# A change to a kernel

A Trainium2 kernel in Tile. Each change is traced through the code before it is run; then its result is given, and at the end why.

## The inputs

From the reference program:

~~~python
D_MODEL = 1024
BATCH = 1
SEQ = 512
DEPTH = 2
N_A = DEPTH // 2
N_B = DEPTH - N_A
HG_HEADS = 8
HG_EXPAND = 128
HG_FDIM = HG_HEADS * HG_EXPAND
HG_HEAD_V = D_MODEL // HG_HEADS
HG_CHUNK = 64
DA_HEADS = 8
DA_HEAD_DIM = D_MODEL // (2 * DA_HEADS)
DA_V_DIM = 2 * DA_HEAD_DIM
DA_QDIM = DA_HEADS * 2 * DA_HEAD_DIM
DA_VDIM_TOTAL = DA_HEADS * DA_V_DIM
Q_BLOCK = 128
REL_BUCKETS = 32
REL_MAX_DIST = 128
D_FF = 2816
CONV_W = 3
EPS = 1e-6
kernel_name = 'yoco_hgrn2_diffattn_convffn'
_drawn_inputs = setup_inputs
def setup_inputs(seed: int = 0) -> dict:
    key = jax.random.key(seed)
    ks = jax.random.split(key, 22)
    def nrm(k, shape, scale):
        return jax.random.normal(k, shape, jnp.float32) * scale
    def gain(k, shape):
        return 1.0 + nrm(k, shape, 0.02)
    D = D_MODEL
    return {
        'x': nrm(ks[0], (BATCH, SEQ, D), 1.0),
        'a_w_in': nrm(ks[1], (N_A, D, 3 * HG_FDIM + HG_HEADS * HG_HEAD_V), D ** -0.5),
        'a_w_out': nrm(ks[2], (N_A, HG_HEADS * HG_HEAD_V, D), (HG_HEADS * HG_HEAD_V) ** -0.5),
        'a_gnorm': gain(ks[3], (N_A, HG_HEADS * HG_HEAD_V)),
        'a_lb_logits': nrm(ks[4], (N_A + 1, HG_FDIM), 0.5),
        'b_w_q': nrm(ks[5], (N_B, D, DA_QDIM), D ** -0.5),
        'b_w_o': nrm(ks[6], (N_B, DA_VDIM_TOTAL, D), DA_VDIM_TOTAL ** -0.5),
        'b_lam_q1': nrm(ks[7], (N_B, DA_HEAD_DIM), 0.1),
        'b_lam_k1': nrm(ks[8], (N_B, DA_HEAD_DIM), 0.1),
        'b_lam_q2': nrm(ks[9], (N_B, DA_HEAD_DIM), 0.1),
        'b_lam_k2': nrm(ks[10], (N_B, DA_HEAD_DIM), 0.1),
        'b_subln': gain(ks[11], (N_B, DA_V_DIM)),
        'kv_norm': gain(ks[12], (D,)),
        'kv_w': nrm(ks[13], (D, DA_QDIM + DA_VDIM_TOTAL), D ** -0.5),
        'rel_table': nrm(ks[14], (REL_BUCKETS, DA_HEADS), 0.5),
        'norm_mix': gain(ks[15], (DEPTH, D)),
        'norm_ffn': gain(ks[16], (DEPTH, D)),
        'ffn_w_up': nrm(ks[17], (DEPTH, D, 2 * D_FF), D ** -0.5),
        'ffn_conv_w': nrm(ks[18], (DEPTH, CONV_W, 2 * D_FF), CONV_W ** -0.5),
        'ffn_conv_b': nrm(ks[19], (DEPTH, 2 * D_FF), 0.02),
        'ffn_w_down': nrm(ks[20], (DEPTH, D_FF, D), D_FF ** -0.5),
        'final_norm': gain(ks[21], (D,)),
    }
def setup_inputs(seed=0):
    import zlib
    import numpy as np
    out = dict(_drawn_inputs(seed))
    spreads = {}
    factors = {'a_gnorm': 4.178,
     'b_lam_k1': 24.272,
     'b_lam_q2': 21.912,
     'b_lam_k2': 33.955,
     'b_subln': 24.53,
     'kv_norm': 4.083,
     'norm_ffn': 2.907,
     'final_norm': 7.537,
     'b_lam_q1': 8.0,
     'ffn_conv_b': 2.777}
    for name, (base, spread) in spreads.items():
        noise = np.random.default_rng([zlib.crc32(name.encode()), seed]).standard_normal(out[name].shape)
        drawn = base * np.exp(spread * noise) if base else spread * noise
        out[name] = __import__('jax').numpy.asarray(drawn.astype(out[name].dtype))
    for name, factor in factors.items():
        out[name] = (out[name] * factor).astype(out[name].dtype)
    return out
~~~

## The kernel

This version passes the check below. Parts that the changes do not touch are left out, as marked.

~~~python
import math
from contextlib import ExitStack
import numpy as np
import concourse.bass as bass
import concourse.tile as tile
from concourse import mybir
from concourse._compat import with_exitstack
F32 = mybir.dt.float32
F32R = mybir.dt.float32r
I32 = mybir.dt.int32
AF = mybir.ActivationFunctionType
ALU = mybir.AluOpType
AX = mybir.AxisListType
PSUM = bass.MemoryType.PSUM
P = 128
T = 512
D = 1024
KD = D // P
NH = 8
# ... lines 20 to 25 stand in the diff
    def enter(self, ctx):
        tc = self.tc
        self.cp = ctx.enter_context(tc.tile_pool(name="const", bufs=1))
        self.wp = ctx.enter_context(tc.tile_pool(name="weights", bufs=3))
# ... lines 30 to 36 stand in the diff
            self.nc.sync.dma_start(t, src)
        return t
    def split(self, x, hi, lo, gain=None):
        nc = self.nc
        if gain is None:
            nc.scalar.copy(hi, x)
            nc.vector.tensor_tensor(lo, x, hi.bitcast(F32), ALU.subtract)
        else:
            nc.scalar.activation(hi, x, AF.Identity, scale=gain)
            nc.vector.scalar_tensor_tensor(lo, x, gain, hi.bitcast(F32), ALU.mult, ALU.subtract)
    def x_split(self, n, g, pool=None):
        pool = pool or self.xp
        g = None if g is None else self.gain(g, n)
        hi = pool.tile([P, T], F32R, tag="xs", name=f"xh{n}", bufs=2 * KD)
        lo = pool.tile([P, T], F32R, tag="xs", name=f"xl{n}", bufs=2 * KD)
        self.split(self.x[n], hi, lo, g)
        return hi, lo
# ... lines 54 to 59 stand in the diff
            self.split(st[:, :width], hi[:, :width], lo[:, :width])
        else:
            for k in range(width // cols):
                c = slice(k * cols, (k + 1) * cols)
                self.split(st[:, c], hi[:, c], lo[:, c], self.gain(gain, k0 + k))
        return hi, lo
    def mm3(self, out, s, m, start, stop):
        mm = self.nc.tensor.matmul
# ... lines 68 to 75 stand in the diff
            j = k - w[2] if len(w) > 2 else k
            c = slice(j * P, (j + 1) * P)
            self.mm3(ps, (hi[:, c], lo[:, c]), xs[k], k == first, k == last)
    def proj_first(self, items, xs, last=KD - 1):
        for ps, w in items:
# ... lines 81 to 86 stand in the diff
            nc.scalar.activation(acc, x, AF.Square)
        else:
            sq = self.sp.tile([P, T], F32, tag="sq", name="sq", bufs=2)
            nc.scalar.activation(sq, x, AF.Square)
            nc.vector.tensor_tensor(acc, acc, sq, ALU.add)
    def rsqrt(self, ms, name):
        v, sp = self.nc.vector, self.sp
        def tmp(dt=F32):
            return sp.tile([P, 4], dt, tag="rs", name=f"rs_{name}", bufs=6)
        i, j = tmp(I32), tmp(I32)
        v.tensor_scalar(i, ms.bitcast(I32), 1, None, ALU.logical_shift_right)
        v.tensor_scalar(j, i, -1.0, float(0x5F3759DF), ALU.mult, ALU.add)
        r = j.bitcast(F32)
        for _ in range(3):
            t, u, rn = tmp(), tmp(), tmp()
            v.scalar_tensor_tensor(t, r, -0.5, ms, ALU.mult, ALU.mult)
            v.tensor_tensor(u, t, r, ALU.mult)
            v.scalar_tensor_tensor(rn, u, 1.5, r, ALU.add, ALU.mult)
            r = rn
# ... lines 106 to 112 stand in the diff
        nc.vector.tensor_scalar(ms, ss[:, 0:4], 1.0 / n, EPS, ALU.mult, ALU.add)
        rc = sp.tile([P, 4], F32, tag="rcol", name=f"rcol_{name}")
        nc.vector.tensor_copy(rc, self.rsqrt(ms, name))
# ... lines 116 to 149 stand in the diff
            om = hp.tile([P, NH], F32, tag="om", name="om")
            s.activation(lb, dl, AF.Sigmoid)
            s.activation(om, dl, AF.Sigmoid, scale=-1.0)
# ... lines 153 to 156 left out
            oacc = hp.tile([P, T], F32, tag="oacc", name="oacc")
            ys = [(hp.tile([P, T], F32R, tag=f"yh{h}", name=f"yh{h}"),
                   hp.tile([P, T], F32R, tag=f"yl{h}", name=f"yl{h}")) for h in range(NH)]
            def big(tag, name, bufs):
# ... lines 161 to 174 stand in the diff
                        c = slice((k % 4) * 256, (k % 4) * 256 + 256)
                        self.mm3(ps[:, :256], (xs[k][0][:, tk], xs[k][1][:, tk]), (hi[:, c], lo[:, c]),
                                 k == 0, k == KD - 1)
                    s.activation(vt[:, j], ps[:, :256], AF.Identity, scale=rc[:, j:j + 1])
                return vt
            def prep(h, f_ps, q_ps):
                tmp = lambda nm: big("tmp", nm, 4)
                fe = tmp("fe")
                v.tensor_tensor(fe, f_ps, rb, ALU.mult)
                sf, sn = tmp("sf"), tmp("sn")
                s.activation(sf, fe, AF.Sigmoid)
                s.activation(sn, fe, AF.Sigmoid, scale=-1.0)
# ... lines 187 to 193 stand in the diff
                s.activation(sq, qe, AF.Sigmoid)
                r1 = hp.tile([P, 10, P], F32, tag="r1", name="r1", bufs=2)
# ... lines 196 to 202 left out
                v.tensor_tensor(r1[:, 8], r1[:, 9], F4[:, 1], ALU.mult)
                suf = hp.tile([P, 2, P], F32, tag="suf", name="suf")
                tot = hp.tile([P, P], F32, tag="tot", name="tot")
# ... lines 206 to 212 stand in the diff
                v.tensor_tensor(k4v[:, 0:2], kv_[:, 0:2], suf, ALU.mult)
                ks[4] = k4
                r2 = hp.tile([P, 7, 32, 4], F32, tag="r2", name="r2", bufs=1)
# ... lines 216 to 225 left out
                v.tensor_tensor(su2[:, 1], t4[:, 2], t4[:, 3], ALU.mult)
# ... lines 227 to 238 stand in the diff
                    v.tensor_tensor(q16v[:, i_], r2[:, ty], bc4(t4[:, 0]), ALU.mult)
                b, tt = 16, tot16
                while b < 128:
                    n = T // (2 * b)
# ... lines 243 to 249 stand in the diff
                    v.tensor_tensor(half(kn)[:, 0], half(ks[b])[:, 0], bcb(tv[:, 1]), ALU.mult)
# ... lines 251 to 254 left out
                far = hp.tile([P, 3, P], F32, tag="far", name="far")
                q128 = qs[128]
                v.tensor_scalar(far[:, 0], q128[:, 256:384], tt[:, 1:2], None, ALU.mult)
                v.tensor_scalar(far[:, 1], q128[:, 384:512], tt[:, 2:3], None, ALU.mult)
                v.tensor_scalar(far[:, 2], far[:, 1], tt[:, 1:2], None, ALU.mult)
# ... lines 260 to 266 stand in the diff
                    row = slice(32 * g, 32 * g + 32)
                    mm(pa[row, c * P:c * P + 80], ks[1][:, st], r1[:, :, 8 * bk:8 * bk + 8],
# ... lines 269 to 275 stand in the diff
                       qs[16][:, 32 * bk + 16:32 * bk + 32], start=True, stop=True, tile_position=(0, 32 * g))
                for u in range(8):
                    c, g = u // 2, u % 2
                    mm(pb[64 * g:64 * g + 32, 64 + c * 32:96 + c * 32], ks[32][:, 64 * u:64 * u + 32],
                       qs[32][:, 64 * u + 32:64 * u + 64], start=True, stop=True, tile_position=(0, 64 * g))
# ... lines 281 to 287 stand in the diff
                mm(ch(pc, 1), ch(k128, 0), far[:, 0], start=True, stop=True)
                mm(ch(pc, 2), ch(k128, 0), far[:, 2], start=True, stop=True)
# ... lines 290 to 294 left out
                sdv = sdt.rearrange("p c (n i) -> p c i n", i=4)
                mk = self.mask
                p1 = pav[:, :, 0:80].rearrange("p c (y n) -> p c y n", y=10)
                m1 = mk[:, 0:80].rearrange("p (y n) -> p y n", y=10)
# ... lines 299 to 312 stand in the diff
                    row = slice(32 * g, 32 * g + 32)
                    s.copy(sct[row, :, 32 * g:32 * g + 32], sdt[row])
                for g in range(2):
                    row = slice(64 * g, 64 * g + 32)
                    s.copy(sct[row, :, 64 * g + 32:64 * g + 64],
                           pb[row, 64:192].rearrange("p (c o) -> p c o", c=4))
                s.copy(sct[0:64, :, 64:128], pb[0:64, 192:448].rearrange("p (c o) -> p c o", c=4))
# ... lines 320 to 326 stand in the diff
                    n0 = (0, 3, 5)
# ... lines 328 to 330 left out
            def gate(h, g_ps):
                ge, sg = big("tmp", "ge", 4), big("tmp", "sg", 4)
                v.tensor_tensor(ge, g_ps, rb, ALU.mult)
                s.activation(sg, ge, AF.Sigmoid)
# ... lines 335 to 376 stand in the diff
                self.proj(ps, w, ys, range(k0, k0 + wd), 0, kt - 1)
            finish(n, ps)
    def ffn(self, layer, xs, acc, on_tile):
        tc, nc, a = self.tc, self.nc, self.a
# ... lines 381 to 392 stand in the diff
                u = us[count % 3]
# ... lines 394 to 401 left out
            def pair(j, pg, pv):
                cg = conv(pg, j)
                s.activation(cg, cg, AF.Silu)
                cv = conv(pv, KF + j)
# ... lines 406 to 477 stand in the diff
                t = ap.tile([P, T], F32, tag=tag, name=tag)
                v.tensor_tensor(t, ps, by, ALU.mult)
                return t
            def values(qt):
# ... lines 482 to 488 stand in the diff
                        c = slice((k % 4) * 256, (k % 4) * 256 + 256)
                        self.mm3(ps[:, :256], (xkv[k][0][:, tk], xkv[k][1][:, tk]), (hi[:, c], lo[:, c]),
                                 k == 0, k == KD - 1)
                    s.activation(vt[:, j], ps[:, :256], AF.Identity, scale=rc[:, j:j + 1])
# ... lines 493 to 574 stand in the diff
    with ExitStack() as ctx:
# ... lines 576 to 583 stand in the diff
            def on_tile(n):
                if g is not None:
# ... lines 586 to 600 stand in the diff
        t.ffn(0, xs, acc, nxt[2])
        if stop == "x2":
            return dump()
        xs, acc, nxt = nxt[0], nxt[1], stage(4)
# ... lines 605 to 607 left out
        xs, acc, nxt = nxt[0], nxt[1], stage(None)
# ... lines 609 to 619 stand in the diff
    k, n = w.shape
    return np.ascontiguousarray(w.reshape(k // P, P, n // P, P).transpose(2, 1, 0, 3).reshape(n // P, P, k))
# ... lines 622 to 641 left out
    rel = 128 - (np.arange(384) - 127)
# ... lines 643 to 646 left out
    hot = np.zeros((32, 384), np.float32)
# ... lines 648 to 651 left out
    neg = np.broadcast_to(np.where(rel >= 0, 0, -1e30).astype(np.float32), (NH, 384))
    return hot, np.ascontiguousarray(neg)
def pack(i):
    hot, neg = t5_buckets()
# ... lines 656 to 659 left out
    d = {
        "x_t": np.ascontiguousarray(i["x"][0].T).reshape(KD, P, T),
        "w_fqg": fqg,
        "w_i": by_quarter(iv),
# ... lines 664 to 674 stand in the diff
        "w_down": np.stack([by_tile(w) for w in i["ffn_w_down"]]),
# ... lines 676 to 685 stand in the diff
def kernel(**inputs):
# ... lines 687 to 698 left out
~~~

## The check

Each version is built for the chip and then run in the instruction-level simulator with its race detector on. The run must end, and the outputs must be finite and agree with the reference within bounds. A version can fail by a data race, a semaphore race, a deadlock, NaN or inf, wrong values, a read of memory that it has not written, or a refusal by the build. The simulator fills memory that was never written with NaN and refuses most reads of bytes that still belong to an earlier tile. Tile gives a tile its slot at its first write; tiles of one tag take their slots in the order in which the code first writes them, while other ready work may be reordered; a deadlock over slots is found when the kernel is built. The race detector takes semaphore waits and drains, with what follows from them, as order. Queue order serves between TensorE's matmuls and transposes, except in the row-tile case below; on another engine it does not order a compute instruction's write after an earlier compute instruction's read, whatever the distance. It also counts as data races, when nothing orders them, two engines on one PSUM bank and 32-partition quadrant, reads included; two matmuls from different row tiles of one tiling mode into one bank and quadrant; and two Pool instructions in which different Q7 cores both read or both write the same 16 partitions, the cores being counted from each operand's start partition. A wait on an engine's compute instruction covers its earlier compute instructions. Most reads of SBUF or PSUM bytes last written under another tensor's name are refused, padding included.

## Change 1, to the kernel above

~~~diff
--- before.py
+++ after.py
@@ -20,6 +20,7 @@
 DFF = 2816
 KF = DFF // P
 EPS = 1e-6
+KB, QB = 6, 3
 class Trunk:
     def __init__(self, tc, a, o):
         self.tc, self.nc, self.a, self.o = tc, tc.nc, a, o
@@ -30,7 +31,6 @@
         self.xp = ctx.enter_context(tc.tile_pool(name="xsplit", bufs=2 * KD))
         self.sp = ctx.enter_context(tc.tile_pool(name="small", bufs=2))
         self.dp = ctx.enter_context(tc.tile_pool(name="scratch", bufs=1, space=bass.MemoryType.DRAM))
-        self.ps = ctx.enter_context(tc.tile_pool(name="psum", bufs=1, space=PSUM))
     def const(self, shape, name, src=None, dt=F32):
         t = self.cp.tile(shape, dt, tag=name, name=name)
         if src is not None:
@@ -54,6 +54,8 @@
     def weights(self, src, width=1024, gain=None, k0=0, cols=P):
         st = self.wp.tile([P, 1024], F32, tag="wst", name="wst", bufs=3)
         self.nc.sync.dma_start(st[:, :width], src)
+        return self.weight_parts(st, width, gain, k0, cols)
+    def weight_parts(self, st, width=1024, gain=None, k0=0, cols=P):
         hi = self.wp.tile([P, 1024], F32R, tag="whi", name="whi")
         lo = self.wp.tile([P, 1024], F32R, tag="wlo", name="wlo")
         if gain is None:
@@ -68,8 +70,12 @@
         mm(out, s[0], m[0], start=start, stop=False)
         mm(out, s[0], m[1], start=False, stop=False)
         mm(out, s[1], m[0], start=False, stop=stop)
-    def bank(self, tag, bufs):
-        return self.ps.tile([P, T], F32, tag=tag, name=tag, bufs=bufs)
+    def banks(self, ctx, name, **tags):
+        self.ps = ctx.enter_context(self.tc.tile_pool(name=f"ps_{name}", bufs=1, space=PSUM, reuse_waits="tile"))
+        self.tags = tags
+    def bank(self, tag="mm"):
+        n, size = self.tags[tag]
+        return self.ps.tile([P, size * T], F32, tag=tag, name=tag, bufs=n)
     def proj(self, ps, w, xs, ks, first=0, last=KD - 1):
         hi, lo = w[0], w[1]
         for k in ks:
@@ -81,6 +87,10 @@
             self.proj(ps, w, xs, range(last))
         for ps, w in items:
             self.proj(ps, w, xs, [last])
+    def proj_across(self, items, xs):
+        for k in range(KD):
+            for ps, w in items:
+                self.proj(ps, w, xs, [k])
     def sq_add(self, acc, x, first):
         nc = self.nc
         if first:
@@ -106,7 +116,7 @@
         return r
     def rstd(self, acc, name, n=D):
         nc, sp = self.nc, self.sp
-        ss = self.bank("mm", 4)
+        ss = self.bank("mm")
         for c in range(4):
             nc.tensor.matmul(ss[:, c:c + 1], acc[:, c * P:(c + 1) * P], self.ones[:, 0:1], start=True, stop=True)
         ms = sp.tile([P, 4], F32, tag="rms", name=f"rms_{name}")
@@ -116,34 +126,44 @@
         dg = sp.tile([P, 4, P], F32, tag="rdiag", name=f"rdiag_{name}", bufs=1)
         for c in range(4):
             nc.vector.tensor_scalar(dg[:, c], self.ident, rc[:, c:c + 1], None, ALU.mult)
-        rb_ps = self.bank("mm", 4)
+        rb_ps = self.bank("mm")
         nc.tensor.matmul(rb_ps, self.ones, dg.rearrange("p c t -> p (c t)"), start=True, stop=True)
         rb = sp.tile([P, T], F32, tag="rbc", name=f"rbc_{name}")
         nc.scalar.copy(rb, rb_ps)
-        return rb, rc
+        return rb, rc, rb_ps
     def setup(self):
         nc, a = self.nc, self.a
-        self.ident = self.const([P, P], "ident", a["c_ident"])
+        self.gains = self.cp.tile([P, 7, KD], F32, tag="gains", name="gains")
+        nc.scalar.dma_start(self.gains, a["gains"])
+        self.x = [self.const([P, T], f"x{n}") for n in range(KD)]
         self.ones = self.const([P, P], "ones")
         nc.gpsimd.memset(self.ones, 1.0)
-        self.eps = self.const([P, 1], "eps")
-        nc.gpsimd.memset(self.eps, EPS)
-        self.gains = self.const([P, 7, KD], "gains", a["gains"])
-        self.mask = self.const([P, 144], "mask", a["c_mask"], I32)
-        self.lbl = self.const([P, 2, NH], "lbl", a["lb"])
-        self.x = [self.const([P, T], f"x{n}") for n in range(KD)]
-        self.cw = self.const([P, 2, 3, 2 * KF], "cw", a["conv_w"])
-        self.cb = self.const([P, 2, 2 * KF], "cb", a["conv_b"])
-        self.subg = self.const([P, 1], "subg", a["subln"])
-        self.bias_vector()
+    def setup_rest(self):
+        nc, a = self.nc, self.a
+        pk = self.cp.tile([P, 497], F32, tag="pack", name="pack")
+        nc.scalar.dma_start(pk, a["pack"])
+        self.ident = pk[:, 0:128]
+        self.lbl = pk[:, 128:144].rearrange("p (r h) -> p r h", r=2)
+        self.cw = pk[:, 144:408].rearrange("p (l i n) -> p l i n", l=2, i=3)
+        self.cb = pk[:, 408:496].rearrange("p (l n) -> p l n", l=2)
+        self.subg = pk[:, 496:497]
+        self.mask = self.cp.tile([P, 144], I32, tag="mask", name="mask")
+        nc.scalar.dma_start(self.mask, a["c_mask"])
     def gain(self, which, n):
         return self.gains[:, which, n:n + 1]
-    def hgrn(self, xs, acc, on_tile):
+    def hgrn(self, start, xs, acc, on_tile):
         tc, nc, a, sp = self.tc, self.nc, self.a, self.sp
         v, s = nc.vector, nc.scalar
         with ExitStack() as ctx:
             hp = ctx.enter_context(tc.tile_pool(name="hgrn", bufs=1))
-            rb, rc = self.rstd(acc, "n0")
+            self.banks(ctx, "hgrn", mm=(4, 1), at=(4, 1))
+            f_w, q_w = start
+            f_ps, q_ps = self.bank(), self.bank()
+            self.proj_across([(f_ps, f_w), (q_ps, q_w)], xs)
+            self.setup_rest()
+            for n in range(KD):
+                self.sq_add(acc, self.x[n], n == 0)
+            rb, rc, _ = self.rstd(acc, "n0")
             dl = hp.tile([P, NH], F32, tag="dl", name="dl")
             v.tensor_tensor(dl, self.lbl[:, 0], self.lbl[:, 1], ALU.subtract)
             lb = hp.tile([P, NH], F32, tag="lb", name="lb")
@@ -161,14 +181,14 @@
                 return hp.tile([P, T], F32, tag=tag, name=name, bufs=bufs)
             def project(n):
                 w = self.weights(a["w_fqg"][n])
-                ps = self.bank("mm", 4)
+                ps = self.bank("mm")
                 self.proj(ps, w, xs, range(KD))
                 return ps
             def values(qt):
                 ws = [self.weights(a["w_i"][qt, hf]) for hf in range(2)]
                 vt = hp.tile([P, 4, 256], F32, tag="vt", name="vt", bufs=2)
                 for j in range(4):
-                    ps = self.bank("mm", 4)
+                    ps = self.bank("mm")
                     tk = slice(j * P, (j + 1) * P)
                     for k in range(KD):
                         hi, lo = ws[k // 4]
@@ -187,7 +207,7 @@
                 F = big("F", "F", 1)
                 v.tensor_scalar(F, sf, om[:, h:h + 1], lb[:, h:h + 1], ALU.mult, ALU.add)
                 ks = {}
-                ks[1] = big("K", "k1", 5)
+                ks[1] = big("K", "k1", KB)
                 v.tensor_scalar(ks[1], sn, om[:, h:h + 1], None, ALU.mult)
                 qe, sq = tmp("qe"), tmp("sq_")
                 v.tensor_tensor(qe, q_ps, rb, ALU.mult)
@@ -206,7 +226,7 @@
                 v.tensor_tensor(suf[:, 1], F4[:, 2], F4[:, 3], ALU.mult)
                 v.tensor_tensor(suf[:, 0], F4[:, 1], suf[:, 1], ALU.mult)
                 v.tensor_tensor(tot, F4[:, 0], suf[:, 0], ALU.mult)
-                k4 = big("K", "k4", 5)
+                k4 = big("K", "k4", KB)
                 kv_, k4v = by4(ks[1]), by4(k4)
                 s.copy(k4v[:, 3], kv_[:, 3])
                 v.tensor_tensor(k4v[:, 2], kv_[:, 2], F4[:, 3], ALU.mult)
@@ -227,12 +247,12 @@
                 v.tensor_tensor(su2[:, 0], t4[:, 1], su2[:, 1], ALU.mult)
                 v.tensor_tensor(tot16, t4[:, 0], su2[:, 0], ALU.mult)
                 by16 = lambda t: t.rearrange("p (n i o) -> p i n o", i=4, o=4)
-                k16 = big("K", "k16", 5)
+                k16 = big("K", "k16", KB)
                 s.copy(by16(k16)[:, 3], by16(k4)[:, 3])
                 v.tensor_tensor(by16(k16)[:, 2], by16(k4)[:, 2], bc4(t4[:, 3]), ALU.mult)
                 v.tensor_tensor(by16(k16)[:, 0:2], by16(k4)[:, 0:2], bc4(su2), ALU.mult)
                 ks[16] = k16
-                qs = {16: big("Q", "q16", 3)}
+                qs = {16: big("Q", "q16", QB)}
                 q16v = by16(qs[16])
                 s.copy(q16v[:, 0], r2[:, 0])
                 for i_, ty in ((1, 1), (2, 4), (3, 6)):
@@ -243,7 +263,7 @@
                     tv = tt.rearrange("p (n h) -> p h n", h=2)
                     half = lambda t: t.rearrange("p (n h o) -> p h n o", h=2, o=b)
                     bcb = lambda t: t.unsqueeze(2).broadcast_to([P, n, b])
-                    qn, kn = big("Q", f"q{2 * b}", 3), big("K", f"k{2 * b}", 5)
+                    qn, kn = big("Q", f"q{2 * b}", QB), big("K", f"k{2 * b}", KB)
                     s.copy(half(qn)[:, 0], half(qs[b])[:, 0])
                     v.tensor_tensor(half(qn)[:, 1], half(qs[b])[:, 1], bcb(tv[:, 0]), ALU.mult)
                     s.copy(half(kn)[:, 1], half(ks[b])[:, 1])
@@ -260,7 +280,7 @@
                 return r1, r2, qs, ks, far
             def intra(h, vt, r1, r2, qs, ks, far):
                 mm = nc.tensor.matmul
-                pa = self.bank("at", 4)
+                pa = self.bank("at")
                 for bk in range(16):
                     c, g = bk // 4, bk % 4
                     st = slice(32 * bk, 32 * bk + 32)
@@ -269,7 +289,7 @@
                        start=True, stop=True, tile_position=(0, 32 * g))
                     mm(pa[row, c * P + 80:c * P + 128], ks[4][:, st], r2[:, 1:7, 2 * bk:2 * bk + 2, :],
                        start=True, stop=True, tile_position=(0, 32 * g))
-                pb = self.bank("at", 4)
+                pb = self.bank("at")
                 for bk in range(16):
                     c, g = bk // 4, bk % 4
                     mm(pb[32 * g:32 * g + 32, c * 16:c * 16 + 16], ks[16][:, 32 * bk:32 * bk + 32],
@@ -281,7 +301,7 @@
                 for c in range(4):
                     mm(pb[0:64, 192 + c * 64:256 + c * 64], ks[64][:, P * c:P * c + 64],
                        qs[64][:, P * c + 64:P * c + 128], start=True, stop=True, tile_position=(0, 0))
-                pc, pd = self.bank("at", 4), self.bank("at", 4)
+                pc, pd = self.bank("at"), self.bank("at")
                 ch = lambda t, c: t[:, c * P:(c + 1) * P]
                 q128, k128 = qs[128], ks[128]
                 mm(ch(pc, 0), ch(k128, 0), ch(q128, 1), start=True, stop=True)
@@ -299,14 +319,17 @@
                 p2 = pav[:, :, 80:128].rearrange("p c (y n o) -> p c y n o", y=6, o=4)
                 m2 = mk[:, 80:128].rearrange("p (y n o) -> p y n o", y=6, o=4)
                 sd16 = sdt.rearrange("p c (n i o) -> p c i n o", i=4, o=4)
-                for c in range(4):
-                    v.copy_predicated(sdv[:, c], m1[:, 0:4], p1[:, c, 0:4])
-                    v.copy_predicated(sdv[:, c, 1:4], m1[:, 4:9:2], p1[:, c, 4:9:2])
-                    v.copy_predicated(sdv[:, c, 2:4], m1[:, 5:8:2], p1[:, c, 5:8:2])
-                    v.copy_predicated(sdv[:, c, 3], m1[:, 9], p1[:, c, 9])
-                    v.copy_predicated(sd16[:, c, 1:4], m2[:, 0:3], p2[:, c, 0:3])
-                    v.copy_predicated(sd16[:, c, 2:4], m2[:, 3:5], p2[:, c, 3:5])
-                    v.copy_predicated(sd16[:, c, 3], m2[:, 5], p2[:, c, 5])
+                def put(dst, m, src):
+                    m = m.unsqueeze(1).broadcast_to([P, 4] + list(m.shape)[1:])
+                    v.copy_predicated(dst, m, src)
+                put(sdv[:, :, 0:4], m1[:, 0:4], p1[:, :, 0:4])
+                put(sdv[:, :, 1:4], m1[:, 4:9:2], p1[:, :, 4:9:2])
+                put(sdv[:, :, 2:4], m1[:, 5:8:2], p1[:, :, 5:8:2])
+                put(sdv[:, :, 3], m1[:, 9], p1[:, :, 9])
+                for n in range(2):
+                    put(sd16[:, :, 1:4, n], m2[:, 0:3, n], p2[:, :, 0:3, n])
+                    put(sd16[:, :, 2:4, n], m2[:, 3:5, n], p2[:, :, 3:5, n])
+                    put(sd16[:, :, 3, n], m2[:, 5, n], p2[:, :, 5, n])
                 m16 = mk[:, 128:144].unsqueeze(1).broadcast_to([P, 4, 16])
                 v.copy_predicated(sdt[:, :, 16:32], m16, pb[:, 0:64].rearrange("p (c o) -> p c o", c=4))
                 for g in range(4):
@@ -320,7 +343,7 @@
                 sco = hp.tile([P, 6, P], F32, tag="sco", name="sco")
                 v.tensor_copy(sco[:, 0:4], pc.rearrange("p (c o) -> p c o", c=4))
                 s.copy(sco[:, 4:6], pd[:, 0:256].rearrange("p (c o) -> p c o", c=2))
-                po = self.bank("at", 4)
+                po = self.bank("at")
                 vh = lambda j: vt[:, j, (h % 2) * P:(h % 2 + 1) * P]
                 for j in range(4):
                     mm(ch(po, j), vh(j), sct[:, j], start=True, stop=(j == 0))
@@ -335,42 +358,58 @@
                 gg = big("gg", "gg", 2)
                 v.tensor_tensor(gg, ge, sg, ALU.mult)
                 return gg
-            def readout(h, po, gg):
+            def keep(h, po):
+                o = big("o", "o", 2)
+                self.sq_add(oacc, po, h == 0)
+                s.copy(o, po)
+                return o
+            def readout(h, o, gg):
                 y = big("tmp", "y", 4)
-                self.sq_add(oacc, po, h == 0)
-                v.scalar_tensor_tensor(y, po, self.gain(6, h), gg, ALU.mult, ALU.mult)
+                v.scalar_tensor_tensor(y, o, self.gain(6, h), gg, ALU.mult, ALU.mult)
                 self.split(y, *ys[h])
+            vt, pr, o = {}, {}, {}
             for h in range(NH):
-                f_ps = project(3 * h)
-                q_ps = project(3 * h + 1)
-                pr = prep(h, f_ps, q_ps)
+                if h:
+                    f_ps, q_ps = project(3 * h), project(3 * h + 1)
+                pr[h] = prep(h, f_ps, q_ps)
                 if h % 2 == 0:
-                    vt = values(h // 2)
-                g_ps = project(3 * h + 2)
-                gg = gate(h, g_ps)
-                po = intra(h, vt, *pr)
-                readout(h, po, gg)
-            rb2, _ = self.rstd(oacc, "o")
+                    vt[h // 2] = values(h // 2)
+                if h:
+                    o[h - 1] = keep(h - 1, intra(h - 1, vt[(h - 1) // 2], *pr.pop(h - 1)))
+                if h > 1:
+                    readout(h - 2, o[h - 2], gate(h - 2, project(3 * h - 4)))
+                if h == 2:
+                    self.bias_vector()
+            gg = [gate(h, project(3 * h + 2)) for h in (NH - 2, NH - 1)]
+            readout(NH - 2, o[NH - 2], gg[0])
+            o[NH - 1] = keep(NH - 1, intra(NH - 1, vt[3], *pr.pop(NH - 1)))
+            readout(NH - 1, o[NH - 1], gg[1])
+            memo = []
+            def rb2():
+                if not memo:
+                    memo.append(self.rstd(oacc, "o")[0])
+                return memo[0]
             self.residual(a["w_ao"], ys, KD, on_tile, rb2, True)
-    def residual(self, w_src, ys, kt, on_tile, rb=None, late=False):
-        nc, v = self.nc, self.nc.vector
+    def residual(self, w_src, ys, kt, on_tile, rb=None, late=False, extra=()):
+        v = self.nc.vector
         def finish(n, ps):
             if rb is not None:
                 t = self.sp.tile([P, T], F32, tag="res", name="res", bufs=1)
-                v.tensor_tensor(t, ps, rb, ALU.mult)
+                v.tensor_tensor(t, ps, rb(), ALU.mult)
                 v.tensor_tensor(self.x[n], self.x[n], t, ALU.add)
             else:
                 v.tensor_tensor(self.x[n], self.x[n], ps, ALU.add)
             on_tile(n)
         n0 = 0
         if late:
-            n0 = 3
-            items = [(self.bank("mm", 4), self.weights(w_src[n])) for n in range(n0)]
+            banks = [self.bank() for _ in range(self.tags["mm"][0] - 1)] + list(extra)
+            n0 = min(len(banks), KD, 4)
+            items = [(banks[n], self.weights(w_src[n])) for n in range(n0)]
             self.proj_first(items, ys, kt - 1)
             for n in range(n0):
                 finish(n, items[n][0])
         for n in range(n0, KD):
-            ps = self.bank("mm", 4)
+            ps = self.bank()
             for k0 in range(0, kt, 8):
                 wd = min(8, kt - k0)
                 w = self.weights(w_src[n, :, k0 * P:(k0 + wd) * P], wd * P) + (k0,)
@@ -381,12 +420,13 @@
         v, s = nc.vector, nc.scalar
         with ExitStack() as ctx:
             fp = ctx.enter_context(tc.tile_pool(name=f"ffn{layer}", bufs=1, reuse_waits="tile"))
+            self.banks(ctx, f"ffn{layer}", mm=(8, 1))
             us = [fp.tile([P, T + 2], F32, tag=f"u{i}", name=f"u{i}") for i in range(3)]
             for u in us:
                 nc.gpsimd.memset(u[:, 0:2], 0.0)
             hid = [(fp.tile([P, T], F32R, tag=f"hh{j}", name=f"hh{j}"),
                     fp.tile([P, T], F32R, tag=f"hl{j}", name=f"hl{j}")) for j in range(KF)]
-            rb, _ = self.rstd(acc, f"f{layer}")
+            rb, _, _ = self.rstd(acc, f"f{layer}")
             count = 0
             def conv(ps, n):
                 nonlocal count
@@ -406,72 +446,69 @@
                 v.tensor_tensor(cv, cv, cg, ALU.mult)
                 self.split(cv, *hid[j])
             up = a["w_up"][layer]
-            first = [(self.bank("mm", 4), self.weights(up[n])) for n in range(3)]
+            first = [(self.bank("mm"), self.weights(up[n])) for n in range(3)]
             self.proj_first(first, xs)
-            ps3 = self.bank("mm", 4)
+            ps3 = self.bank("mm")
             self.proj(ps3, self.weights(up[3]), xs, range(KD))
             pair(0, first[0][0], first[1][0])
             pair(1, first[2][0], ps3)
             for j in range(2, KF):
                 pp = []
                 for n in (2 * j, 2 * j + 1):
-                    ps = self.bank("mm", 4)
+                    ps = self.bank("mm")
                     self.proj(ps, self.weights(up[n]), xs, range(KD))
                     pp.append(ps)
                 pair(j, *pp)
             self.residual(a["w_down"][layer], hid, KF, on_tile)
     def bias_vector(self):
-        with self.tc.tile_pool(name="bias", bufs=1) as bp:
-            self._bias_vector(bp)
-    def _bias_vector(self, bp):
         nc, a = self.nc, self.a
-        def tmp(shape, name, src=None):
-            t = bp.tile(shape, F32, tag=name, name=name)
-            if src is not None:
-                nc.sync.dma_start(t, src)
-            return t
-        tab = tmp([32, NH], "tab", a["rel_table"])
-        hot = tmp([32, 384], "hot", a["c_hot"])
-        neg = tmp([NH, 384], "neg", a["c_neg"])
-        ps = self.bank("at", 4)
-        nc.tensor.matmul(ps[:NH, :384], tab, hot, start=True, stop=True)
-        u = tmp([NH, 384], "bvec")
-        nc.vector.tensor_tensor(u, ps[:NH, :384], neg, ALU.add)
+        tab = self.sp.tile([P, T], F32, tag="sq", name="btab", bufs=2)
+        nc.scalar.dma_start(tab[0:32, 0:NH + 384], a["rel"])
+        u = self.sp.tile([P, T], F32, tag="sq", name="bvec", bufs=2)
+        nc.scalar.dma_start(u[0:NH, 0:384], a["c_neg"])
+        ps = self.bank("at")
+        nc.tensor.matmul(ps[:NH, :384], tab[0:32, 0:NH], tab[0:32, NH:NH + 384], start=True, stop=True)
+        nc.vector.tensor_tensor(u[0:NH, 0:384], u[0:NH, 0:384], ps[:NH, :384], ALU.add)
         self.bdram = self.dp.tile([NH, 384], F32, tag="bdram", name="bdram")
-        nc.sync.dma_start(self.bdram, u)
-        lm = tmp([64, 4], "lam", a["lam"])
-        pr = tmp([64, 2], "lamp")
-        nc.vector.tensor_tensor(pr, lm[:, 0:4:2], lm[:, 1:4:2], ALU.mult)
-        pl = self.bank("at", 4)
-        nc.tensor.matmul(pl[:, 0:2], self.ones[0:64, :], pr, start=True, stop=True)
-        e = tmp([P, 2], "lame")
-        nc.scalar.activation(e, pl[:, 0:2], AF.Exp)
-        self.lam = self.const([P, 2, 4], "lamc")
-        nc.gpsimd.memset(self.lam[:, 0], 1.0)
-        d = tmp([P, 1], "lamd")
-        nc.vector.tensor_tensor(d, e[:, 1:2], e[:, 0:1], ALU.subtract)
-        for i in range(4):
-            nc.vector.tensor_scalar(self.lam[:, 1, i:i + 1], d, -LAMBDA_INIT, None, ALU.add)
+        nc.sync.dma_start(self.bdram, u[0:NH, 0:384])
     def attention(self, xkv, acc, on_tile):
         tc, nc, a = self.tc, self.nc, self.a
         v, s = nc.vector, nc.scalar
         mm = nc.tensor.matmul
         with ExitStack() as ctx:
             ap = ctx.enter_context(tc.tile_pool(name="attn", bufs=2, reuse_waits="tile"))
-            rb, rc = self.rstd(acc, "n1")
-            rbq = ap.tile([P, T], F32, tag="rbq", name="rbq", bufs=1)
-            v.tensor_scalar(rbq, rb, 0.125, None, ALU.mult)
-            nb = ap.tile([P, NH, 256], F32, tag="nb", name="nb", bufs=1)
+            self.banks(ctx, "attn", mm=(2, 1), sc=(2, 2), ot=(2, 1))
             anti = ap.tile([P, P], F32, tag="anti", name="anti", bufs=1)
             nc.sync.dma_start(anti, a["c_anti"])
-            for h0 in range(0, NH, 2):
-                hk = ap.tile([P, 2, 256], F32, tag="hk", name="hk", bufs=2)
+            nb = ap.tile([P, NH, 256], F32, tag="nb", name="nb", bufs=1)
+            def bias(h0):
+                hk = ap.tile([P, 2, 256], F32, tag="pm", name="hk")
                 for i in range(2):
                     row = self.bdram[h0 + i, 0:256]
                     nc.sync.dma_start(hk[:, i], bass.AP(row.tensor, row.offset, [[1, P], [1, 256]]))
-                pb = self.bank("at", 4)
+                pb = self.bank("ot")
                 mm(pb, anti, hk.rearrange("p i x -> p (i x)"), start=True, stop=True)
                 s.copy(nb[:, h0:h0 + 2].rearrange("p i x -> p (i x)"), pb)
+            def minus_lambda():
+                lm = ap.tile([64, 4], F32, tag="lm", name="lm", bufs=1)
+                nc.sync.dma_start(lm, a["lam"])
+                pr = ap.tile([64, 2], F32, tag="lmp", name="lmp", bufs=1)
+                v.tensor_tensor(pr, lm[:, 0:4:2], lm[:, 1:4:2], ALU.mult)
+                pl = self.bank("ot")
+                mm(pl[:, 0:2], self.ones[0:64, :], pr, start=True, stop=True)
+                e = ap.tile([P, 2], F32, tag="lme", name="lme", bufs=1)
+                s.activation(e, pl[:, 0:2], AF.Exp)
+                d = ap.tile([P, 1], F32, tag="lmd", name="lmd", bufs=1)
+                v.tensor_tensor(d, e[:, 1:2], e[:, 0:1], ALU.subtract)
+                lam = ap.tile([P, 1], F32, tag="lam", name="lam", bufs=1)
+                v.tensor_scalar(lam, d, -LAMBDA_INIT, None, ALU.add)
+                return lam
+            kq_w = [self.weights(a["w_kq"][n], gain=2 + n) for n in range(2)]
+            items = [(self.bank(), w) for w in kq_w]
+            self.proj_first(items, xkv)
+            rb, rc, _ = self.rstd(acc, "n1")
+            rbq = ap.tile([P, T], F32, tag="rbq", name="rbq", bufs=1)
+            v.tensor_scalar(rbq, rb, -0.125, None, ALU.mult)
             ys = [(ap.tile([P, T], F32R, tag=f"yh{h}", name=f"yh{h}", bufs=1),
                    ap.tile([P, T], F32R, tag=f"yl{h}", name=f"yl{h}", bufs=1)) for h in range(NH)]
             def evac(ps, by, tag):
@@ -482,7 +519,7 @@
                 ws = [self.weights(a["w_v"][qt, hf], gain=2, k0=4 * hf, cols=256) for hf in range(2)]
                 vt = ap.tile([P, 4, 256], F32, tag="vt", name="vt")
                 for j in range(4):
-                    ps = self.bank("mm", 4)
+                    ps = self.bank()
                     tk = slice(j * P, (j + 1) * P)
                     for k in range(KD):
                         hi, lo = ws[k // 4]
@@ -493,82 +530,76 @@
                 return vt
             def head(h, kt, qt, vt):
                 sums = ap.tile([P, 2, 4], F32, tag="sums", name="sums")
-                coef = ap.tile([P, 2, 4], F32, tag="coef", name="coef")
-                po = self.bank("at", 4)
+                r0 = ap.tile([P, 4], F32, tag="r0", name="r0")
+                po = self.bank("ot")
+                ms = ap.tile([P, 4], F32, tag="oms", name="oms")
                 for i in range(4):
                     n = (i + 1) * P
-                    near = slice(max(0, n - 256), n)
-                    nw = near.stop - near.start
-                    p = []
+                    far = max(0, n - 256)
+                    sc = self.bank("sc").rearrange("p (c x) -> p c x", c=2)
                     for c in range(2):
                         row = slice(64 * c, 64 * c + 64)
-                        sc = self.bank("at", 4)
-                        mm(sc[:, :n], qt[row, i * P:(i + 1) * P], kt[row, 0:n], start=True, stop=True)
-                        st = ap.tile([P, 4], F32, tag="stat", name="stat", bufs=4)
-                        init = -3e38
-                        if near.start:
-                            v.tensor_reduce(st[:, 0:1], sc[:, 0:near.start], AX.X, ALU.max)
-                            init = st[:, 0:1]
-                        sn = ap.tile([P, 256], F32, tag="sn", name="sn", bufs=2)
-                        v.tensor_tensor_reduce(sn[:, :nw], sc[:, near], nb[:, h, 256 - nw:], 1.0, init,
-                                               ALU.add, ALU.max, st[:, 1:2])
-                        v.tensor_scalar(st[:, 2:3], st[:, 1:2], -1.0, None, ALU.mult)
-                        pt = ap.tile([P, T], F32, tag="p", name="p", bufs=4)
-                        if near.start:
-                            s.activation(pt[:, 0:near.start], sc[:, 0:near.start], AF.Exp, bias=st[:, 2:3],
-                                         accum_out=st[:, 3:4])
-                            s.activation(pt[:, near], sn[:, :nw], AF.Exp, bias=st[:, 2:3], accum_out=st[:, 0:1])
-                            v.tensor_tensor(sums[:, c, i:i + 1], st[:, 0:1], st[:, 3:4], ALU.add)
-                        else:
-                            s.activation(pt[:, near], sn[:, :nw], AF.Exp, bias=st[:, 2:3],
-                                         accum_out=sums[:, c, i:i + 1])
-                        p.append(pt)
-                    v.reciprocal(coef[:, :, i], sums[:, :, i])
-                    v.tensor_tensor(coef[:, 1, i:i + 1], coef[:, 1, i:i + 1], self.lam[:, 1, i:i + 1], ALU.mult)
-                    t = ap.tile([P, T], F32, tag="pm", name="pm", bufs=2)
-                    v.tensor_scalar(t[:, :n], p[1][:, :n], coef[:, 1, i:i + 1], None, ALU.mult)
-                    at = ap.tile([P, T], F32, tag="attn", name="attn", bufs=2)
-                    v.scalar_tensor_tensor(at[:, :n], p[0][:, :n], coef[:, 0, i:i + 1], t[:, :n], ALU.mult, ALU.add)
-                    pt_ = self.bank("at", 4)
+                        mm(sc[:, c, :n], qt[row, i * P:(i + 1) * P], kt[row, 0:n], start=True, stop=True)
+                    st = ap.tile([P, 2, 2], F32, tag="stat", name="stat", bufs=4)
+                    if far:
+                        v.tensor_reduce(st[:, :, 0], sc[:, :, 0:far], AX.X, ALU.min)
+                    pt = ap.tile([P, 2, T], F32, tag="p", name="p", bufs=2)
+                    for c in range(2):
+                        v.tensor_tensor_reduce(sc[:, c, far:n], sc[:, c, far:n], nb[:, h, 256 - n + far:], 1.0,
+                                               st[:, c, 0:1] if far else 3e38, ALU.add, ALU.min, st[:, c, 1:2])
+                        s.activation(pt[:, c, :n], sc[:, c, :n], AF.Exp, bias=st[:, c, 1:2], scale=-1.0,
+                                     accum_out=sums[:, c, i:i + 1])
+                    r1 = ap.tile([P, 2], F32, tag="r1", name="r1", bufs=4)
+                    v.reciprocal(r1[:, 0:1], sums[:, 1, i:i + 1])
+                    v.scalar_tensor_tensor(r1[:, 1:2], sums[:, 0, i:i + 1], r1[:, 0:1], lam, ALU.mult, ALU.mult)
+                    at = ap.tile([P, T], F32, tag="pm", name="at")
+                    v.scalar_tensor_tensor(at[:, :n], pt[:, 1, :n], r1[:, 1:2], pt[:, 0, :n], ALU.mult, ALU.add)
+                    tp = self.bank("ot")
                     for j in range(i + 1):
-                        nc.tensor.transpose(pt_[:, j * P:(j + 1) * P], at[:, j * P:(j + 1) * P], self.ident)
-                    aT = ap.tile([P, T], F32, tag="aT", name="aT", bufs=2)
-                    s.copy(aT[:, :n], pt_[:, :n])
+                        nc.tensor.transpose(tp[:, j * P:(j + 1) * P], at[:, j * P:(j + 1) * P], self.ident)
+                    aT = ap.tile([P, T], F32, tag="aT", name="aT")
+                    s.copy(aT[:, :n], tp[:, :n])
+                    oi = slice(i * P, (i + 1) * P)
                     for j in range(i + 1):
-                        mm(po[:, i * P:(i + 1) * P], aT[:, j * P:(j + 1) * P],
+                        mm(po[:, oi], aT[:, j * P:(j + 1) * P],
                            vt[:, j, (h % 2) * P:(h % 2 + 1) * P], start=(j == 0), stop=(j == i))
-                sq = self.sp.tile([P, T], F32, tag="sq", name="sq", bufs=2)
-                s.activation(sq, po, AF.Square)
-                ms = ap.tile([P, 4], F32, tag="oms", name="oms")
-                v.tensor_reduce(ms, sq.rearrange("p (i x) -> p i x", i=4), AX.X, ALU.add)
+                    v.reciprocal(r0[:, i:i + 1], sums[:, 0, i:i + 1])
+                    sq = self.sp.tile([P, T], F32, tag="sq", name="sq", bufs=2)
+                    s.activation(sq[:, :P], po[:, oi], AF.Square, scale=r0[:, i:i + 1], accum_out=ms[:, i:i + 1])
                 me = ap.tile([P, 4], F32, tag="ome", name="ome")
                 v.tensor_scalar(me, ms, 1.0 / P, EPS, ALU.mult, ALU.add)
-                r = self.rsqrt(me, "o")
+                r = ap.tile([P, 4], F32, tag="or", name="or")
+                v.tensor_tensor(r, r0, self.rsqrt(me, "o"), ALU.mult)
                 on = ap.tile([P, T], F32, tag="on", name="on")
                 for i in range(4):
-                    c = slice(i * P, (i + 1) * P)
-                    s.activation(on[:, c], po[:, c], AF.Identity, scale=r[:, i:i + 1])
-                pt_ = self.bank("at", 4)
+                    oi = slice(i * P, (i + 1) * P)
+                    s.activation(on[:, oi], po[:, oi], AF.Identity, scale=r[:, i:i + 1])
+                tp = self.bank("ot")
                 for i in range(4):
-                    c = slice(i * P, (i + 1) * P)
-                    nc.tensor.transpose(pt_[:, c], on[:, c], self.ident)
-                self.split(pt_, *ys[h], self.subg2)
-            first = [(self.bank("mm", 4), self.weights(a["w_kq"][0], gain=2))]
-            self.proj_first(first, xkv)
+                    oi = slice(i * P, (i + 1) * P)
+                    nc.tensor.transpose(tp[:, oi], on[:, oi], self.ident)
+                self.split(tp, *ys[h], self.subg2)
             for h in range(NH):
-                if h == 0:
-                    kp = first[0][0]
+                if h:
+                    kp = self.bank()
+                    self.proj(kp, self.weights(a["w_kq"][2 * h], gain=2), xkv, range(KD))
+                    qp = self.bank()
+                    self.proj(qp, self.weights(a["w_kq"][2 * h + 1], gain=3), xkv, range(KD))
                 else:
-                    kp = self.bank("mm", 4)
-                    self.proj(kp, self.weights(a["w_kq"][2 * h], gain=2), xkv, range(KD))
-                kt = evac(kp, rb, "kt")
-                qp = self.bank("mm", 4)
-                self.proj(qp, self.weights(a["w_kq"][2 * h + 1], gain=3), xkv, range(KD))
-                qt = evac(qp, rbq, "qt")
+                    kp, qp = items[0][0], items[1][0]
+                kt, qt = evac(kp, rb, "kt"), evac(qp, rbq, "qt")
                 if h % 2 == 0:
                     vt = values(h // 2)
+                if h == 0:
+                    lam = minus_lambda()
+                    for h0 in range(0, NH, 2):
+                        bias(h0)
                 head(h, kt, qt, vt)
-            self.residual(a["w_o"], ys, KD, on_tile, None, True)
+            extra = []
+            for _ in range(2):
+                b2 = self.bank("sc")
+                extra += [b2[:, 0:T], b2[:, T:2 * T]]
+            self.residual(a["w_o"], ys, KD, on_tile, None, True, extra)
 LAMBDA_INIT = 0.8 - 0.6 * math.exp(-0.3 * 1)
 def build(tc, a, o, stop=None):
     nc = tc.nc
@@ -576,8 +607,6 @@
         t = Trunk(tc, a, o)
         t.enter(ctx)
         t.setup()
-        t.subg2 = t.const([P, 1], "subg2")
-        nc.vector.tensor_scalar(t.subg2, t.subg, 1.0 - LAMBDA_INIT, None, ALU.mult)
         def stage(g):
             acc = t.sp.tile([P, T], F32, tag="acc", name="acc")
             xs = []
@@ -586,15 +615,22 @@
                     xs.append(t.x_split(n, None if g == "plain" else g))
                 t.sq_add(acc, t.x[n], n == 0)
             return xs, acc, on_tile
-        xs, acc, on_tile = stage(0)
+        xs, acc, _ = stage(0)
+        raw = []
         for n in range(KD):
             nc.sync.dma_start(t.x[n], a["x_t"][n])
-            on_tile(n)
+            xs.append(t.x_split(n, 0))
+            if n in (0, 3):
+                w = t.wp.tile([P, 1024], F32, tag="wst", name="wst", bufs=3)
+                nc.sync.dma_start(w, a["w_fqg"][len(raw)])
+                raw.append(t.weight_parts(w))
         def dump():
             for n in range(KD):
                 nc.sync.dma_start(o["out_t"][n], t.x[n])
         nxt = stage(1)
-        t.hgrn(xs, acc, nxt[2])
+        t.hgrn(raw, xs, acc, nxt[2])
+        t.subg2 = t.const([P, 1], "subg2")
+        nc.vector.tensor_scalar(t.subg2, t.subg, 1.0 - LAMBDA_INIT, None, ALU.mult)
         if stop == "x1":
             return dump()
         xs, acc, nxt = nxt[0], nxt[1], stage("plain")
@@ -609,11 +645,17 @@
         t.ffn(1, xs, acc, nxt[2])
         if stop == "x4":
             return dump()
-        rb, _ = t.rstd(nxt[1], "fin")
+        t.banks(ctx, "end", mm=(2, 1))
+        rb, _, rb_ps = t.rstd(nxt[1], "fin")
         for n in range(KD):
-            y = t.sp.tile([P, T], F32, tag="sq", name="fin")
-            nc.vector.scalar_tensor_tensor(y, t.x[n], t.gain(5, n), rb, ALU.mult, ALU.mult)
-            nc.sync.dma_start(o["out_t"][n], y)
+            y = t.xp.tile([P, T], F32, tag="xs", name="fin", bufs=2 * KD)
+            if n in (2, 5):
+                g = t.xp.tile([P, T], F32, tag="xs", name="fing", bufs=2 * KD)
+                nc.scalar.activation(g, t.x[n], AF.Identity, scale=t.gain(5, n))
+                nc.gpsimd.tensor_tensor(y, g, rb, ALU.mult)
+            else:
+                nc.vector.scalar_tensor_tensor(y, t.x[n], t.gain(5, n), rb_ps, ALU.mult, ALU.mult)
+            (nc.sync if n % 2 else nc.scalar).dma_start(o["out_t"][n], y)
 def columns(vec):
     return np.ascontiguousarray(vec.reshape(-1, P).T)
 def by_tile(w):
@@ -664,11 +706,12 @@
         "w_ao": by_tile(i["a_w_out"][0]),
         "gains": np.stack([columns(t) for t in (i["norm_mix"][0], i["norm_ffn"][0], i["kv_norm"], i["norm_mix"][1],
                                                 i["norm_ffn"][1], i["final_norm"], i["a_gnorm"][0])], 1),
-        "lb": np.stack([columns(i["a_lb_logits"][0]), columns(i["a_lb_logits"][1])], 1),
-        "conv_w": np.ascontiguousarray(i["ffn_conv_w"].reshape(2, 3, 2 * KF, P).transpose(3, 0, 1, 2)),
-        "conv_b": np.ascontiguousarray(i["ffn_conv_b"].reshape(2, 2 * KF, P).transpose(2, 0, 1)),
-        "subln": i["b_subln"][0].reshape(P, 1),
-        "rel_table": i["rel_table"],
+        "pack": np.concatenate([
+            np.eye(P, dtype=np.float32), columns(i["a_lb_logits"][0]), columns(i["a_lb_logits"][1]),
+            i["ffn_conv_w"].reshape(2, 3, 2 * KF, P).transpose(3, 0, 1, 2).reshape(P, -1),
+            i["ffn_conv_b"].reshape(2, 2 * KF, P).transpose(2, 0, 1).reshape(P, -1),
+            i["b_subln"][0].reshape(P, 1)], 1),
+        "rel": np.concatenate([i["rel_table"], hot], 1),
         "lam": np.stack([i[k][0] for k in ("b_lam_q1", "b_lam_k1", "b_lam_q2", "b_lam_k2")], 1),
         "w_up": np.stack([by_tile(w).reshape(2, KF, P, D).transpose(1, 0, 2, 3).reshape(2 * KF, P, D)
                           for w in i["ffn_w_up"]]),
@@ -676,10 +719,8 @@
         "w_kq": np.stack([by_tile(i["kv_w"][:, :D]), by_tile(i["b_w_q"][0])], 1).reshape(16, P, D),
         "w_v": by_quarter(i["kv_w"][:, D:]),
         "w_o": by_tile(i["b_w_o"][0]),
-        "c_hot": hot,
         "c_neg": neg,
-        "c_anti": np.ascontiguousarray(np.eye(P, dtype=np.float32)[::-1]),
-        "c_ident": np.eye(P, dtype=np.float32),
+        "c_anti": np.ascontiguousarray(-np.eye(P, dtype=np.float32)[::-1]),
         "c_mask": score_mask(),
     }
     return d
~~~

### Trace

1. The hunks, in order.
 - `KB, QB = 6, 3` sizes tags K and Q. The single PSUM pool is removed.
 - `weights` is divided, with the new `weight_parts` reusing tags whi and wlo.
 - `banks`/`bank` make one PSUM pool per phase. `proj_across` is new.
 - `rstd` takes two "mm" banks and also returns `rb_ps`.
 - `setup`/`setup_rest` pack the constants into `pk` [128, 497].
 - `hgrn` opens mm=(4,1), at=(4,1) and starts from projections issued ahead. The K count changes, and predicated copies are merged by `put`.
 - The head loop is staggered, with `keep`, and `rb2` is lazy.
 - `residual` takes `extra` banks. `ffn` opens mm=(8,1).
 - `bias_vector` moves to tag "sq".
 - `attention` opens mm=(2,1), sc=(2,2), ot=(2,1). Signs are negated, softmax stays in PSUM, normalisation is deferred, and `rstd` is moved after the first projections.
 - `build` has new loads, and the "end" pool has mm=(2,1). Host packing changes.

2. PSUM space. The Trainium skill's PSUM page gives 8 banks of 2 KiB per partition. hgrn uses 4+4 = 8, ffn 8, attention 2 + 2·2 + 2 = 8, and end 2. Each of the first three pools is entered on its method's own ExitStack, so it is closed before the next. No phase exceeds 8.

3. `pk` width: 128 + 16 + 264 + 88 + 1 = 497. With KF = 22, the host rows are 2·3·44 = 264 and 2·44 = 88. The slices 0:128, 128:144, 144:408, 408:496 and 496:497 agree. `lbl` is two groups of 8 columns, matching `r h`. Its DMA is traced before `rstd` reads `self.ident`.

4. hgrn start. `f_ps`, `q_ps` take two of four mm slots, and `rstd` takes `ss` and `rb_ps` as third and fourth. Nothing there has to wait for `f_ps` to be released. `proj_across` alternates two banks, each starting at k = 0 and stopping at k = 7, so the accumulation flags stay separate.

5. Staggered heads. Does `prep(1)` before `intra(0)` lock tag K? One head writes k1, k4, k16, k32, k64, k128, which is 6 = KB. Head 1's k1 waits for head 0's last k1 readers, the `pa` matmuls. Those need only head 0's tiles and an "at" bank, so they are ready work. For Q, q16, q32, q64, q128 on 3 slots need q16's readers (the doubling step and sixteen `pb` matmuls), also independent of q128. "vt" has 2 slots for at most two live quarters. "o" and "gg" hold at most two each. No cycle shows.

6. Lazy `rb2`. In the hgrn residual, `banks` has 4−1 = 3 mm tiles held. `finish(0)` calls `rstd`: `ss` takes the fourth slot, is released once `ms` is computed, and `rb_ps` takes it again. The one spare bank suffices here.

7. `put` merges four chunks. The destination `sdv[:, :, 0:4]` is p, 4, 4, n, and the mask is broadcast to [P, 4, ...]. Source order per element (later predicates after earlier ones) is preserved, and the n loop keeps `sd16` within the same number of dimensions. Only `p1`/`p2` come from PSUM.

8. Attention signs. `rbq` uses −0.125, and `c_anti` is negated, so `nb` is minus the bias and masked places are +1e30. `ALU.min` yields minus the maximum, and `Exp` with scale −1 and that bias gives the usual softmax numerator. For i = 0, far = 0 and the slice is `nb[:, h, 128:]`, width 128. For i = 3, n = 512, far = 256, slice from 0, width 256. `lam` is d − LAMBDA_INIT, already negative; `at` is sum0 times the difference, and `r0` divides it out. The algebra holds.

9. Attention mm slots. The code runs:
 `items = [(self.bank(), w) for w in kq_w]`
 `self.proj_first(items, xkv)`
 `rb, rc, _ = self.rstd(acc, "n1")`.
 `self.bank()` defaults to "mm", whose entry is (2,1). The first matmul of items[0] takes slot 0, and that of items[1] takes slot 1. Then `rstd` does `ss = self.bank("mm")`, the third mm tile, first written by the `ones` matmuls.

10. When do slots 0 and 1 become free? Their only remaining readers are `evac(kp, rb, "kt")` and `evac(qp, rbq, "qt")` at h = 0, where `kp, qp = items[0][0], items[1][0]`. `evac` is `v.tensor_tensor(t, ps, by, ALU.mult)` with `by` = `rb` or `rbq`. `rbq` is computed from `rb`.

11. What does `rb` need? `nc.scalar.copy(rb, rb_ps)` needs `rb_ps`, the matmul of `dg`. `dg` needs `rc`, from `ms`, which reads `ss[:, 0:4]`. So `ss` waits for a slot, the slot waits for `evac`, `evac` waits for `rb`, and `rb` waits for `ss`. Could a reordering open it? The first writes of tag mm follow code order, so items[0] and items[1] hold both slots before `ss`. No other ready instruction reads those two banks. Even a free slot for `ss` would have to come from one of them. The cycle is closed on every schedule.

12. Could `reuse_waits="tile"` or the previous pool lend a slot? The tag has two slots of its own, and sc and ot are separate tags. By contrast, the hgrn start had two spare mm slots (step 4).

13. Remaining attention places. `po` and `tp` share 2 "ot" slots: `tp` for i = 0, then `po`, then each later `tp` reuses the slot whose `aT` copy is done. In `residual`, `banks` is 1 + 4 = 5, so n0 = 4, while whi/wlo have 3 slots. The first item's k = 7 matmuls are independent of the fourth item and may be issued earlier, so that closes.

14. Ends. `g`, `y` and `rb` on Pool are all SBUF, and `rb_ps` is read by VectorE with `t.x[n]` from SBUF, one PSUM input. These are legal. Tag xs is free after ffn 1.

15. Weighing. The arithmetic, constants and hgrn stagger hold up in the printed lines. The wait cycle over the two mm slots in attention is certain and is found when the kernel is built, before anything runs. A space refusal is not excluded, since that total cannot be formed from the printed lines. The forecast is a deadlock at the `ss` tile of `rstd(acc, "n1")`.

Verdict before the run: it deadlocks (chance of passing: 3 in 100).

### Result

The version deadlocked.

~~~text
DeadlockException: Deadlock detected!
Tile mm_5996 (needed by I-5997, InstMatmult from kernel.py::121) is waiting for a slot of tag 'mm' (without tag= or offset=, a tile's tag is its name) of pool 'ps_attn' (bufs=2); all of that tag's slots are held by mm_5946, mm_5947.
Tile whi_6415 (needed by I-6417, InstActivation from kernel.py::45) is waiting for a slot of tag 'whi' (without tag= or offset=, a tile's tag is its name) of pool 'weights' (bufs=3); all of that tag's slots are held by whi_6060, whi_6072, whi_6370.
Tile wst_6699 (needed by I-6700, InstDMACopy from kernel.py::56) is waiting for a slot of tag 'wst' (without tag= or offset=, a tile's tag is its name) of pool 'weights' (bufs=3); all of that tag's slots are held by wst_6413, wst_6606, wst_6651.
If the tiles on a line above must be live at the same time, raise bufs= for their tag or give some of them another tag.
  line 735, in kernel: with tile.TileContext(nc) as tc:
~~~

## Trying a fix

Steps 9 to 11 found this: `mm_5996` is the `ss` tile of `rstd(acc, "n1")`, and `mm_5946` and `mm_5947` are the banks in `items`. The stuck `whi_6415` and `wst_6699` follow from it. `rstd` needs slots outside tag `mm`; the two idle `ot` slots serve and keep the projections first.

~~~diff
--- before.py
+++ after.py
@@ -115,7 +115,7 @@
             r = rn
         return r
-    def rstd(self, acc, name, n=D):
+    def rstd(self, acc, name, n=D, tag="mm"):
         nc, sp = self.nc, self.sp
-        ss = self.bank("mm")
+        ss = self.bank(tag)
         for c in range(4):
             nc.tensor.matmul(ss[:, c:c + 1], acc[:, c * P:(c + 1) * P], self.ones[:, 0:1], start=True, stop=True)
@@ -127,5 +127,5 @@
         for c in range(4):
             nc.vector.tensor_scalar(dg[:, c], self.ident, rc[:, c:c + 1], None, ALU.mult)
-        rb_ps = self.bank("mm")
+        rb_ps = self.bank(tag)
         nc.tensor.matmul(rb_ps, self.ones, dg.rearrange("p c t -> p (c t)"), start=True, stop=True)
         rb = sp.tile([P, T], F32, tag="rbc", name=f"rbc_{name}")
@@ -507,5 +507,5 @@
             items = [(self.bank(), w) for w in kq_w]
             self.proj_first(items, xkv)
-            rb, rc, _ = self.rstd(acc, "n1")
+            rb, rc, _ = self.rstd(acc, "n1", tag="ot")
             rbq = ap.tile([P, T], F32, tag="rbq", name="rbq", bufs=1)
             v.tensor_scalar(rbq, rb, -0.125, None, ALU.mult)
~~~

`ss` and `rb_ps` are the first `ot` tiles written, and their readers, `ms` and the copy to `rb`, need no later bank. `rb` then frees both `mm` slots through the two `evac` calls. PSUM stays at 8 banks. The other `rstd` calls keep their tag. A second fault hidden in the rewritten attention, its two-bank score tiles or the residual with four items on three weight slots remains the main risk, but its slot order closes when traced. Chance of passing: 84 in 100.

The patched version passed the check.

The run confirms that the build orders the patched version and that its outputs pass in the simulator; it was not run on a chip. The patch cures the fault and keeps the projections ahead of `rstd`. It gives up some freedom in `ot`: the tiles of `minus_lambda` and `bias` now follow `ss` and `rb_ps` through its two slots. No other printed `rstd` call needs mending, since each finds a free `mm` slot.

## Why change 1 failed

The rule is that of slots: a tile's first write waits until a slot of its tag is free, and a slot is freed only after the last access to its tile. Where every slot of the tag is held by a tile with a reader that depends on the waiting tile, the cycle is closed, and it is found when the kernel is built. Before the change, `mm` had four slots and attention called `rstd` ahead of its first projection, so `ss` and `rb_ps` took their banks before any tile that waits for `rb`.

On a chip. The build stops while the instructions are being ordered, so no program exists and nothing reaches a chip.

The trace in hindsight. Steps 9 to 11 decided it, and step 12 rightly ruled out a borrowed slot.

Step 13 let the fourth late item of the attention residual wait for one of three whi slots, because the first item's last matmuls can be issued earlier. The patched version keeps `n0` at min(5, 8, 4) = 4 and passed, which bears this out. The same pass bears out steps 4 to 6 on the slots of hgrn, and it settles the space refusal that step 15 left open.

To carry over. When work is moved behind tiles whose readers wait for its result, as a statistic behind projections here, count the slots of each tag that it writes: the tiles held there until the result is ready, plus at least one slot for its own tiles, must fit.
